# A change to a kernel

A Trainium2 kernel in raw Bass. Each change is traced through the code before it is run; then its result is given, and at the end why.

## The inputs

From the reference program:

~~~python
D_MODEL = 1024
BATCH = 1
SEQ = 512
DEPTH = 2
N_A_LAYERS = DEPTH // 2
N_B_LAYERS = DEPTH - N_A_LAYERS
HG_HEADS = 8
HG_DIM = D_MODEL // HG_HEADS
HG_CHUNK = 32
SW_Q_HEADS = 16
SW_KV_HEADS = 4
SW_HEAD_DIM = D_MODEL // SW_Q_HEADS
SW_GROUP = SW_Q_HEADS // SW_KV_HEADS
SW_WINDOW = 128
REL_BUCKETS = 32
REL_MAX_DIST = 128
FFN_DIM = 2816
CONV_WIDTH = 3
ALPHA = (2.0 * DEPTH) ** 0.25
BETA = (8.0 * DEPTH) ** -0.25
LN_EPS = 1e-5
RMS_EPS = 1e-6
DEPTH_2 = 1
HEAD_DIM = 64
MIX_WIDTH = D_MODEL
POOL_WIDTH = MIX_WIDTH // 4
POOL_GROUPS = 4
POOL_GROUP_DIM = POOL_WIDTH // POOL_GROUPS
POOL_WINDOWS = (2, 4, 8, 16)
FOX_WIDTH = MIX_WIDTH // 2
FOX_HEADS = FOX_WIDTH // HEAD_DIM
MEM_HEADS = 4
MEM_WIDTH = MEM_HEADS * HEAD_DIM
N_MEM = 256
Q_BLOCK = 128
EPS = 1e-6
SPLIT_SIZES = (POOL_WIDTH, POOL_WIDTH, FOX_WIDTH, FOX_WIDTH, FOX_WIDTH, FOX_HEADS, FOX_WIDTH, MEM_WIDTH, MEM_WIDTH)
IN_WIDTH = sum(SPLIT_SIZES)
_drawn_inputs = setup_inputs
def setup_inputs(seed=0):
    out = dict(first_inputs(seed))
    for name, value in second_inputs(seed + 1).items():
        if name != "x":
            out[name + "_2"] = value
    return out
def setup_inputs(seed=0):
    import zlib
    import numpy as np
    out = dict(_drawn_inputs(seed))
    spreads = {}
    factors = {'hgrn_lb_logits': 4.292,
     'hgrn_gnorm_w': 8.0,
     'swa_sinks': 8.0,
     'rel_bias': 4.137,
     'ffn_conv_b': 8.0,
     'norm_g_2': 6.59,
     'pool_scale_2': 8.0,
     'fox_q_g_2': 8.0,
     'fox_k_g_2': 8.0,
     'mem_norm_g_2': 8.0,
     'mem_q_g_2': 8.0,
     'mem_k_g_2': 8.0}
    for name, (base, spread) in spreads.items():
        noise = np.random.default_rng([zlib.crc32(name.encode()), seed]).standard_normal(out[name].shape)
        drawn = base * np.exp(spread * noise) if base else spread * noise
        out[name] = __import__('jax').numpy.asarray(drawn.astype(out[name].dtype))
    for name, factor in factors.items():
        out[name] = (out[name] * factor).astype(out[name].dtype)
    return out
~~~

## The kernel

This version passes the check below. Parts that the changes do not touch are left out, as marked.

~~~python
from contextlib import ExitStack
import numpy as np
import concourse.bass as bass
from concourse import mybir
F32 = mybir.dt.float32
F32R = mybir.dt.float32r
U32 = mybir.dt.uint32
ALU = mybir.AluOpType
ACT = mybir.ActivationFunctionType
AX_X = mybir.AxisListType.X
P = 128
D = 1024
KB = D // P
T = 512
TT = T // P
FFN = 2816
FB = FFN // P
DEPTH = 2
HEADS = 8
LEVELS = 7
BLK = 32
SWH = 16
MEM = 256
ALPHA = (2.0 * DEPTH) ** 0.25
LN_EPS = 1e-5
RMS_EPS = 1e-6
NEG = -1e30
# ... lines 28 to 33 stand in the diff
N_F0 = N_HO + 4
N_D0 = N_F0 + FB
N_KV = N_D0 + FB // 2
N_SO = N_KV + 6
N_F1 = N_SO + 4
N_D1 = N_F1 + FB
N_MEM = N_D1 + FB // 2
N_V = N_MEM + 2
N_QM = N_V + 2
N_FG = N_QM + 1
N_QK0 = N_FG + 1
N_GM = N_QK0 + 1
N_OUT = N_GM + 8
N_ALL = N_OUT + 4
# ... lines 48 to 54 left out
    for name, n in table:
        out[name] = (at, at + n)
        at += n
    return out, at
PCOL, NPAR = columns(PARAMS)
CCOL, NCON = columns(CONSTS)
def build(nc, stream, x_t, mem_t, params, consts, masks, sinks, rel_in, w_pool, out):
    bias_rows = nc.dram_tensor("bias_rows", (P, SWH, 2 * P), F32).ap()
    forget_rows = nc.dram_tensor("forget_rows", (8, T), F32).ap()
    bias_toeplitz = bass.AP(bias_rows.tensor, 0, [[SWH * 2 * P - 1, P], [2 * P, SWH], [1, 2 * P]])
    forget_bcast = [bass.AP(forget_rows.tensor, 2 * T * j, [[0, P], [T, 2], [1, T]]) for j in range(4)]
    sinks_bcast = bass.AP(sinks.tensor, 0, [[0, P], [1, SWH]])
    with ExitStack() as ctx:
        def sb(name, shape, dt=F32, scope=ctx):
# ... lines 69 to 74 stand in the diff
        H = sb("H", [P, KB, T])
        AH = sb("AH", [P, KB, T], F32R)
        AL = sb("AL", [P, KB, T], F32R)
        RAW = [sb(f"RAW{s}", [P, 2048]) for s in range(2)]
        WH = [sb(f"WH{s}", [P, 2048], F32R) for s in range(2)]
        WL = [sb(f"WL{s}", [P, 2048], F32R) for s in range(2)]
        PAR = sb("PAR", [P, NPAR])
        CON = sb("CON", [P, NCON])
        with ExitStack() as s:
            SQH, RH = sb("SQH", [P, T], F32, s), sb("RH", [P, T], F32, s)
# ... lines 85 to 94 stand in the diff
            MTB = sb("MTB", [P, 4, MEM], F32, s)
        INV = sb("INV", [P, 2, T])
        SINK3 = SINK[:, :].rearrange("p (o x b) -> p o x b", o=2, x=2)
        par = {k: PAR[:, a:b] for k, (a, b) in PCOL.items()}
        con = {k: CON[:, a:b] for k, (a, b) in CCOL.items()}
# ... lines 100 to 109 stand in the diff
            REL = sb("REL", [BUCKETS, SWH + 2 * P], F32, s)
# ... lines 111 to 118 stand in the diff
                DD = sb("DD", [P, 2, 2, T], F32, s1)
                QT = sb("QT", [P, 2, 2, T], F32, s1)
                KT_ = sb("KT_", [P, 2, 2, T], F32, s1)
                SS = sb("SS", [P, 2, TT, P], F32, s1)
                VV0 = sb("VV0", [P, TT, 2 * P], F32, s1)
                KK, BB, QQ, VV = (KK0, KK1), (BB0, BB1), (QQ0, QQ1), (VV0, VV1)
            with ExitStack() as s1:
                BIAS = sb("BIAS", [P, SWH, 2 * P], F32, s1)
                KT = sb("KT", [P, 2, T], F32, s1)
                VT = sb("VT", [P, TT, 2 * P], F32, s1)
                QB = sb("QB", [P, 8, T], F32, s1)
                PL = sb("PL", [P, 3, 4, 2 * P + 8], F32, s1)
                PT = sb("PT", [P, 2, 8, P], F32, s1)
            with ExitStack() as s1:
                sb("MS_GAP", [P, 40 * 256], F32, s1)
                MS = sb("MS", [P, KB, MEM], F32, s1)
# ... lines 135 to 160 left out
            TO = con["carry"]
        with ExitStack() as s:
            MH, ML = (sb(n, [P, KB, MEM], F32R, s) for n in ("MH", "ML"))
            with ExitStack() as s1:
                TN = sb("TN", [P, KB, T], F32, s1)
        with ExitStack() as s:
            WH4 = sb("WH4", [P, 2048], F32R, s)
            with ExitStack() as s1:
                RAW4 = sb("RAW4", [P, 2048], F32, s1)
            WL4, WH5 = sb("WL4", [P, 2048], F32R, s), sb("WH5", [P, 2048], F32R, s)
            with ExitStack() as s1:
                RAW5 = sb("RAW5", [P, 2048], F32, s1)
            WL5 = sb("WL5", [P, 2048], F32R, s)
        RAW += [RAW2, RAW3, RAW4, RAW5]
# ... lines 175 to 182 stand in the diff
                MR = sb("MR", [P, MEM], F32, s1)
            with ExitStack() as s1:
# ... lines 185 to 197 stand in the diff
        PIECES = ((0,), (1,), (2, 3), (4, 5), (6, 7))
        w_loaded = [sem("w_loaded0"), sem("w_loaded1")]
        e_loaded = [sem("e_loaded0"), sem("e_loaded1")]
        e_hi, e_lo = sem("e_hi"), sem("e_lo")
        w_hi, w_lo, hg_lo, w_used = sem("w_hi"), sem("w_lo"), sem("hg_lo"), sem("w_used")
        consts_in, rel_loaded, mem_loaded = sem("consts_in"), sem("rel_loaded"), sem("mem_loaded")
        x_loaded = [sem(f"x_loaded{q}") for q in range(len(PIECES))]
        first_loaded = [sem(f"first_loaded{q}") for q in range(len(PIECES) - 1)] + [w_loaded[0]]
        first_hi, first_lo, x_high, par_in = sem("first_hi"), sem("first_lo"), sem("x_high"), sem("par_in")
        x_back, inv_loaded = sem("x_back"), sem("inv_loaded")
        a_ready, ah_ready, o_ready, g_ready = sem("a_ready"), sem("ah_ready"), sem("o_ready"), sem("g_ready")
        m_ready, mh_ready = sem("m_ready"), sem("mh_ready")
        rel_mm, rows_made, rows_stored, bias_loaded = (sem(n) for n in ("rel_mm", "rows_made", "rows_stored", "bias_loaded"))
# ... lines 211 to 223 left out
        m_squared, m_added, m_summed, m_rstd, tm_made = (sem(n) for n in ("m_squared", "m_added", "m_summed", "m_rstd", "tm_made"))
# ... lines 225 to 245 left out
        LAST_UNITS = [("mem", b, (2 * h, 2 * h + 1)) for b in range(2) for h in range(2)] + \
# ... lines 247 to 254 left out
        def keys_in(unit):
            return 2 * P if unit[0] == "mem" else (unit[2][0] + 1) * P
        def gate_of(unit):
            return unit[1] if unit[0] == "mem" else (2, 3, 0, 1)[unit[1]]
        def mixed_row(unit):
            return 6 + unit[1] if unit[0] == "mem" else 2 + unit[1]
# ... lines 261 to 288 left out
        def cols_of(half):
            return slice(T // 2 * half, T // 2 * half + T // 2)
        block = ctx.enter_context(nc.Block())
        @block.sync
        def _(sp):
# ... lines 294 to 303 left out
            def load_loop(n0, count):
                skip = extras_before(n0 - 2)
                with sp.Fori(0, count // 2) as i:
# ... lines 307 to 312 left out
            for q, ks in enumerate(PIECES):
                part, ms = slice(256 * ks[0], 256 * ks[-1] + 256), slice(ks[0], ks[-1] + 1)
# ... lines 315 to 329 left out
            load_loop(N_F0 + 4, FB + 2)
# ... lines 331 to 347 left out
            load_loop(N_F1 + 4, FB + 2)
# ... lines 349 to 361 left out
        def _(pool):
            def split_cols(n, raw, w, skip):
                pool.wait_ge(w_hi, hi_done(n, skip))
                for q in range(4):
                    part = slice(512 * q, 512 * q + 512)
                    pool.tensor_tensor(WL[w][:, part], RAW[raw][:, part], WH[w][:, part].bitcast(F32),
                                       ALU.subtract).then_inc(w_lo, 1)
            def split_rows(n, raw, w, skip):
# ... lines 370 to 372 left out
                for q in range(4):
                    part = slice(256 * q, 256 * q + 256)
                    pool.tensor_tensor(wl[:, :, part], raw[:, :, part], wh[:, :, part].bitcast(F32),
                                       ALU.subtract).then_inc(w_lo, 1)
            def span(split, n0, count):
                skip = extras_before(n0)
                with pool.Fori(0, count // 2) as i:
# ... lines 380 to 384 left out
            span(split_cols, N_F0 + 2, FB - 2)
            span(split_rows, N_D0, FB // 2)
            span(split_cols, N_KV + 2, 4)
            span(split_rows, N_SO, 4)
            span(split_cols, N_F1 + 2, FB - 2)
            span(split_rows, N_D1, FB // 2)
# ... lines 391 to 393 left out
        def _(pe):
            def three(out_, wh, wl, xh, xl, start, stop, shared=False):
                pe.matmul(out_, wh, xh, start=start, stop=False, skip_group_check=shared)
                pe.matmul(out_, wh, xl, start=False, stop=False, skip_group_check=shared)
                return pe.matmul(out_, wl, xh, start=False, stop=stop, skip_group_check=shared)
# ... lines 399 to 406 left out
            def col_chunk(n, slot, banks, xh, xl, ms=(0, 1), ready=None, w=T, last=True, mid=None, ks=range(KB), skip=None):
                wh, wl = wcols(slot)
                for k in ks:
# ... lines 410 to 417 left out
                    for m in ms:
                        mm = three(banks[m][:, 0:w], wh[:, k, m * P:m * P + P], wl[:, k, m * P:m * P + P],
                                   xh[:, k], xl[:, k], k == 0, k == KB - 1)
                if last and ks[-1] == KB - 1:
                    mm.then_inc(w_used, 1)
            def tok_chunk(n, slot, outs, c0, c1, xh, xl, last=True, mid=None, ts=None):
                ts = ts or range(len(outs))
                wh, wl = wcols(slot)
                for t in ts:
                    if mid and t == 2:
                        mid()
                    for k in range(KB):
                        if t == 0 and k % 2 == 0:
                            lo_ready(n, k // 2)
                        mm = three(outs[t], xh[:, k, t * P:t * P + P], xl[:, k, t * P:t * P + P],
                                   wh[:, k, c0:c1], wl[:, k, c0:c1], k == 0, k == KB - 1)
                if last and ts[-1] == len(outs) - 1:
                    mm.then_inc(w_used, 1)
            def row_chunk(n, slot, j, xh, xl, first, last, ms=range(8), at=range(8), skip=None):
                wh, wl = wrows(slot)
                for m in ms:
                    if m % 2 == 0:
                        lo_ready(n, m // 2, skip)
                    for k in range(2):
                        xk = bass.ds(2 * j + k, 1)
                        mm = three(bk(at[m]), wh[:, k, m * P:m * P + P], wl[:, k, m * P:m * P + P],
                                   xh[:, xk].squeeze(1), xl[:, xk].squeeze(1), first and k == 0, last and k == 1)
                    if last and m < 7:
# ... lines 446 to 458 stand in the diff
                for n in (last - 1, last):
                    if idx in (0, 2):
                        pe.wait_ge(o_ready, 8 - 2 * (last - n) if idx == 0 else 16)
                    for p in LN_PAIRS[idx]:
                        lo_ready(n, p)
                        block(n, 0, 2 * p, n == last)
                        mm = block(n, 0, 2 * p + 1, n == last)
                        if n == last:
                            mm.then_inc(r_done, 1)
                for i, p in enumerate(LN_PAIRS[idx]):
                    pe.wait_ge(y_ready, 8 * idx + i + 1)
                    block(last - 1, 1, 2 * p, False)
                    block(last, 1, 2 * p, True)
                    if i == 1:
                        first_sums(idx, 0)
                    mm = block(last - 1, 1, 2 * p + 1, False)
                    if i == 3:
                        mm.then_inc(w_used, 1)
                    block(last, 1, 2 * p + 1, True).then_inc(w_used if i == 3 else r_done, 1)
                    if i == 1:
                        first_sums(idx, 1)
# ... lines 480 to 505 left out
            def next_chunks(idx):
                c0 = LN_LAST[idx] + 1
                ks = [2 * p + c for p in LN_PAIRS[idx] for c in range(2)]
                banks = {c0 + c: tuple(bk(2 * pair + m) for m in range(2)) for c, pair in enumerate(LN_NEXT[idx])}
                def part(n, half, places):
                    wh, wl = wcols(slot(n))
                    ts = cols_of(half)
                    for i in places:
# ... lines 514 to 520 left out
                        for m in range(2):
                            mm = three(banks[n][m][:, ts], wh[:, k, m * P:m * P + P], wl[:, k, m * P:m * P + P],
                                       AH[:, k, ts], AL[:, k, ts], i == 0, i == KB - 1)
                    if half == 1 and i == KB - 1:
# ... lines 525 to 537 left out
            def hgrn(it, last):
                kk, bb, qq, vv = KK[it % 2], BB[it % 2], QQ[it % 2], VV[it % 2]
                pair_a, pair_b = bank[2], bank[3]
                def level(lv):
                    out_ = pair_b if lv in (0, 3, 4, 6) else pair_a
# ... lines 543 to 545 left out
                    for h in range(2):
                        for c in range(TT):
                            cs = slice(c * P, c * P + P)
                            if lv < 2:
                                for b in range(0, P, 2 * m):
                                    early, late = (slice(c * P + b + x, c * P + b + x + m) for x in (0, m))
# ... lines 552 to 557 left out
                def turn_kd():
                    pe.wait_ge(kd_made, it + 1)
                    pe.wait_ge(level_picked, 8 * it + 1)
                    for h in range(2):
                        for c in range(TT - 1):
                            mm = pe.transpose(pair_b[:, h, c * P:c * P + P], KD[:, h, c * P:c * P + P], con["ident"])
                    mm.then_inc(kd_turned, 1)
                def chunk_states():
# ... lines 566 to 568 left out
                    for h in range(2):
                        for c in range(TT - 1):
                            mm = pe.matmul(pair_a[:, h, c * P:c * P + P], KD[:, h, c * P:c * P + P],
                                           vv[:, c, h * P:h * P + P], start=True, stop=True)
                    mm.then_inc(kv_mm, 1)
                def outputs():
                    pe.wait_ge(state_made, it + 1)
                    pe.wait_ge(level_picked, 8 * it + 8)
                    for h in range(2):
                        for c in range(TT):
                            cs = slice(c * P, c * P + P)
                            if c:
                                pe.matmul(pair_a[:, h, cs], ST[:, h, (c - 1) * P:c * P], QI[:, h, cs], start=True, stop=False)
                            mm = pe.matmul(pair_a[:, h, cs], vv[:, c, h * P:h * P + P], SS[:, h, c], start=c == 0, stop=True)
                    mm.then_inc(o_mm, 1)
                def sums():
                    pe.wait_ge(o_squared, it + 1)
                    for h in range(2):
                        mm = pe.matmul(pair_b[:, h], con["mean"], E1[:, h], start=True, stop=True)
# ... lines 588 to 606 left out
                def mixed(j, m):
                    if m == 0:
                        pe.wait_ge(gate_made, 4)
                    if m == 2:
                        pe.wait_ge(v_copied, 4)
                        pe.wait_ge(o_ready, 2 * j + 2)
                    row_chunk(N_HO + j, (N_HO + j) % 2, j, OH, OL, j == 0, False, ms=(m,))
# ... lines 614 to 677 left out
                tok_chunk(n, n % 2, outs, 0, 256, AH, AL, ts=ts)
            col_chunk(HG_F[0], 0, (bk(2), bk(3)), AH, AL, ready=(a_ready, 0))
            pe.wait_ge(rel_loaded, 32)
            pe.matmul(bk(7)[0:SWH, 0:2 * P], REL[:, 0:SWH], REL[:, SWH:SWH + 2 * P], start=True, stop=True).then_inc(rel_mm, 1)
            col_chunk(HG_Q[0], 1, (bk(0), bk(1)), AH, AL)
            pe.wait_ge(f_sig, 1)
            values(0, (0, 1, 2, 3))
            pe.wait_ge(consts_in, 64)
            for it in range(4):
                hgrn(it, it == 3)
            def mix_rest():
                pe.wait_ge(o_rstd, 4)
                pe.wait_ge(o_free, 4)
# ... lines 691 to 697 stand in the diff
                    n = n_in + 2 * j
                    if wait:
                        pe.wait_ge(u_read, FB * layer + 2 * j - 1)
                    col_chunk(n, s0, (bk(0), bk(1)), AH, AL, skip=skip)
                    pe.wait_ge(u_read, FB * layer + 2 * j)
                    col_chunk(n + 1, 1 - s0, (bk(2), bk(3)), AH, AL, skip=skip)
                pair(1, wait=False)
                with pe.Fori(2, FB // 2) as j:
                    pair(j)
                s1 = slot(n_down)
                def down(j, s):
                    pe.wait_ge(g_ready, 11 * layer + j + 1)
                    row_chunk(n_down + j, s, j, GH, GL, False, False, at=DOWN_BANK, skip=skip)
                pe.wait_ge(g_ready, 11 * layer + 1)
                row_chunk(n_down, s1, 0, GH, GL, True, False, ms=range(4), at=DOWN_BANK)
                pe.wait_ge(u_read, FB * (layer + 1))
                row_chunk(n_down, s1, 0, GH, GL, True, False, ms=range(4, 8), at=DOWN_BANK)
                with pe.Fori(0, 4) as i:
# ... lines 716 to 722 stand in the diff
            next_chunks(1)
            def sw_half(c, piece, m):
                if (piece, m) == (0, 0):
                    pe.wait_ge(qb_copied, c)
                n = SQ_CHUNK[c]
                wh, wl = wcols(slot(n))
                for k in (2 * piece, 2 * piece + 1):
                    if m == 0 and k % 2 == 0:
                        lo_ready(n, k // 2)
                    mm = three(bk(6 + m), wh[:, k, m * P:m * P + P], wl[:, k, m * P:m * P + P], AH[:, k], AL[:, k], k == 0, k == KB - 1)
                if (piece, m) == (3, 1):
                    mm.then_inc(w_used, 1)
            def sw_piece(c, piece):
# ... lines 736 to 742 left out
            def sw_mixed(j, ms):
                row_chunk(N_SO + j, slot(N_SO + j), j, OH, OL, j == 0, False, ms=ms, at=SO_BANK)
# ... lines 745 to 770 left out
            def sw_weigh(i):
                _, b, tiles = SW_UNITS[i]
                pe.wait_ge(pt_ready, i + 1)
                if i % 2 == 0 and b >= 2:
                    pe.wait_ge(o_ready, 8 + b - 1)
# ... lines 776 to 792 left out
            for u in range(16):
# ... lines 794 to 806 left out
                if u == 13:
                    pe.wait_ge(o_ready, 12)
# ... lines 809 to 817 left out
                    sw_piece(1, 2)
                if u == 1:
                    pe.wait_ge(v_copied_sw, 1)
                if u:
                    sw_weigh(u - 1)
                if u in (2, 6):
                    sw_half(2 + u // 6, 0, 0)
                    sw_half(2 + u // 6, 0, 1)
                if u == 10:
                    pe.wait_ge(qb_copied, 4)
                    pe.wait_ge(o_ready, 10)
            pe.wait_ge(pt_ready, 16)
            sw_weigh(15)
            sw_mixed(0, (4, 5))
# ... lines 832 to 838 stand in the diff
                ts = cols_of(half)
                for i, p in enumerate(LN_PAIRS[3]):
                    pe.wait_ge(h_squared, 4 * half + i + 1)
                    for c in range(2):
                        mm = pe.matmul(bk(6 + half)[:, ts], con["mean"], SQ2[:, half, i, c], start=i == 0 and c == 0, stop=i == 3 and c == 1)
                mm.then_inc(h_summed, 1)
            def head_sum(i):
                pe.wait_ge(n_squared, i + 1)
                pe.matmul(bk(5), con["mean64"], SQH[:, :], start=True, stop=True).then_inc(n_summed, 1)
            def half(n, m):
                wh, wl = wcols(slot(n))
                for k in range(KB):
                    if m == 0 and k % 2 == 0:
                        lo_ready(n, k // 2)
                    mm = three(bk(6 + m), wh[:, k, m * P:m * P + P], wl[:, k, m * P:m * P + P], AH[:, k], AL[:, k], k == 0, k == KB - 1)
# ... lines 854 to 866 left out
            def value(part, t):
                n = N_V + part
                wh, wl = (w[slot(n)][:, :].rearrange("p (k c) -> p k c", k=4) for w in (WH, WL))
                ts = slice(t * P, t * P + P)
# ... lines 871 to 881 left out
            def score(i):
# ... lines 883 to 885 left out
                if kind == "mem":
                    for t, n in enumerate(tiles):
                        for x in range(2):
                            rows = slice(64 * x, 64 * x + 64)
                            mm = pe.matmul(bk(x)[:, 256 * t:256 * t + 256], QMN[rows, b, n * P:n * P + P], KM[rows, b], start=True, stop=True)
                else:
# ... lines 892 to 894 left out
                    for x in range(2):
                        rows = slice(64 * x, 64 * x + 64)
# ... lines 897 to 920 left out
            def pool_map(b):
                pe.wait_ge(pool_w_loaded, 16)
                pe.wait_ge(pooled, 1)
                if b:
                    pe.wait_ge(o_ready, 22)
                pe.matmul(bk(5), WP[:, b], PD[:, b], start=True, stop=True).then_inc(pool_mm, 1)
            def mixed_out(j, ms):
                row_chunk(N_OUT + j, slot(N_OUT + j), OUT_PAIR[j], OH, OL, j == 0, j == 3, ms=ms, at=OUT_BANK)
# ... lines 929 to 962 left out
            for u in range(20):
# ... lines 964 to 990 left out
                if u == 18:
                    pe.wait_ge(sg_made, 5)
                    pe.wait_ge(o_ready, 18)
# ... lines 994 to 997 left out
            pe.wait_ge(o_ready, 20)
# ... lines 999 to 1002 left out
            pe.wait_ge(o_ready, 23)
# ... lines 1004 to 1008 left out
            pe.wait_ge(o_ready, 24)
            mixed_out(3, range(8))
        @block.scalar
        def _(act):
# ... lines 1013 to 1029 left out
            act.dma_start(ROWM[:, :], rel_in[BUCKETS:BUCKETS + SWH, SWH:]).then_inc(consts_in, 16)
            act.dma_start(REL[:, 0:SWH], rel_in[0:BUCKETS, 0:SWH]).then_inc(rel_loaded, 16)
            act.dma_start(REL[:, SWH:], rel_in[0:BUCKETS, SWH:]).then_inc(rel_loaded, 16)
            for q, ks in enumerate(PIECES):
                part = slice(256 * ks[0], 256 * ks[-1] + 256)
# ... lines 1035 to 1043 left out
            act.activation(LB[:, 2:4], LB[:, 2:4], ACT.Exp).then_inc(lb_exp, 1)
            act.dma_start(CON[:, :], consts[:, 0:NCON]).then_inc(consts_in, 16)
            act.dma_start(MASK[:, :, :], masks).then_inc(consts_in, 16)
            act.dma_start(SINK[:, :], sinks_bcast).then_inc(consts_in, 16)
# ... lines 1048 to 1053 left out
            def forget(it):
                act.preload_act_table_set("sigmoid_and_others")
                if it >= 2:
                    act.wait_ge(o_ready, 2 * it - 2)
                act.wait_ge(w_used, HG_F[it] + 1)
                act.activation(E1[:, :, :], bank[1][:, :, :], ACT.Sigmoid).then_inc(f_sig, 1)
# ... lines 1060 to 1062 left out
                act.activation(E1[:, :, :], E1[:, :, :], ACT.Ln).then_inc(lf_made, 1)
# ... lines 1064 to 1070 left out
            def gate(it):
                act.preload_act_table_set("silu_and_others")
                if it:
                    act.wait_ge(o_ready, 2 * it)
# ... lines 1075 to 1094 left out
            def hgrn(it, last):
# ... lines 1096 to 1115 left out
                act.activation(E1[:, :, :], bank[2][:, :, :], ACT.Square).then_inc(o_squared, 1)
                act.wait_ge(o_summed, it + 1)
                rstd(E1[:, :, :], bank[3][:, :, :], float(D // P), con["eps_rms"]).then_inc(o_rstd, 1)
# ... lines 1119 to 1122 left out
            act.dma_start(bias_rows.rearrange("t h j -> h t j"),
                          ROWS[:, :].unsqueeze(1).broadcast_to([SWH, P, 2 * P])).then_inc(rows_stored, 16)
# ... lines 1125 to 1141 left out
            def layer_norm(idx, g, b, load=None):
# ... lines 1143 to 1173 left out
                def high(half, p):
                    ts, ms = cols_of(half), slice(2 * p, 2 * p + 2)
# ... lines 1176 to 1230 left out
            def ffn(n_in, n_down, layer):
                with act.Fori(0, FB // 2) as j:
                    act.preload_act_table_set("silu_and_others")
                    act.wait_ge(u_read, FB * layer + 2 * j + 1)
                    act.activation(CB[:, :, :], CA[:, :, :], ACT.Silu).then_inc(a_silu, 1)
# ... lines 1236 to 1238 left out
                with act.Fori(0, 2) as j:
                    split_loop(n_down + 1, 2, j)
                    split_loop(n_down + 2, 2, j)
                if layer == 0:
# ... lines 1243 to 1245 left out
                if layer == 1:
                    act.wait_ge(tm_made, KB)
# ... lines 1248 to 1251 left out
                split_extra(N_KV + 1 if layer == 0 else N_MEM)
                split_next(n_down + 8)
                if layer == 0:
# ... lines 1255 to 1261 left out
            act.wait_ge(o_ready, 8)
# ... lines 1263 to 1274 left out
            def sw_expo(i):
# ... lines 1276 to 1278 left out
                for r in range(4):
                    row = PL[:, s, r, 0:2 * P + 1]
                    ins = act.activation(row, row, ACT.Exp, bias=NMAX[:, s, r:r + 1], accum_out=SUMS[:, s, r:r + 1])
# ... lines 1282 to 1286 left out
            def sw_query(c):
                pair = bank[1] if c == 0 else bank[3]
                act.wait_ge(w_used, SQ_CHUNK[c] + 1)
                act.activation(QB[:, 2 * c:2 * c + 2], pair[:, :, :], ACT.Copy).then_inc(qb_copied, 1)
# ... lines 1291 to 1320 left out
            def expo(i):
# ... lines 1322 to 1325 left out
                for r in range(2 * len(tiles)):
                    row = PL2[:, s, r // 2, 256 * (r % 2):256 * (r % 2) + 256] if kind == "mem" else PL2[:, s, r, 0:keys_in(LAST_UNITS[i])]
                    ins = act.activation(row, row, ACT.Exp, bias=NMAX[:, s, r:r + 1], accum_out=SUMS[:, s, r:r + 1])
# ... lines 1329 to 1336 left out
            def gate(j, second):
                act.preload_act_table_set("silu_and_others")
                act.wait_ge(w_used, E_CHUNK[j] + 1)
                if j == 2:
                    act.wait_ge(o_ready, 18)
# ... lines 1342 to 1414 left out
            for m in range(KB):
                act.wait_ge(out_ready, m + 1)
                act.dma_start(out[:, m], H[:, m]).then_inc(stored, 16)
            act.wait_ge(stored, 16 * KB)
        @block.vector
        def _(dve):
            for q, ks in enumerate(PIECES):
                part = slice(256 * ks[0], 256 * ks[-1] + 256)
                dve.wait_ge(first_hi, q + 1)
                dve.tensor_tensor(WL[0][:, part], RAW[0][:, part], WH[0][:, part].bitcast(F32), ALU.subtract).then_inc(first_lo, 1)
                for m in ks:
                    dve.wait_ge(x_high, m + 1)
                    dve.tensor_tensor(AL[:, m], H[:, m], AH[:, m].bitcast(F32), ALU.subtract).then_inc(a_ready, 1)
            def split_lo(n):
                if n in BY_DVE:
# ... lines 1430 to 1433 left out
                    for half in range(2):
                        part = (slice(None), slice(None), slice(512 * half, 512 * half + 512)) if n >= N_HO else (slice(None), slice(1024 * half, 1024 * half + 1024))
                        dve.tensor_tensor(wl[part], raw[part], wh[part].bitcast(F32), ALU.subtract).then_inc(hg_lo, 1)
            dve.wait_ge(par_in, 16)
            lb = par["lb"].rearrange("p (l h) -> p l h", l=2)
            dve.tensor_tensor(LB[:, 0], lb[:, 0], lb[:, 1], ALU.max)
            dve.drain()
            for i in range(2):
                ins = dve.tensor_tensor(LB[:, 2 + i], lb[:, i], LB[:, 0], ALU.subtract)
# ... lines 1443 to 1449 left out
            dve.tensor_tensor(LB[:, 1], LB[:, 2], LB[:, 3], ALU.add)
            dve.drain()
            dve.reciprocal(LB[:, 1], LB[:, 1])
            dve.drain()
            dve.tensor_tensor(LB[:, 0], LB[:, 2], LB[:, 1], ALU.mult)
            dve.drain()
            dve.tensor_scalar(LB[:, 1], LB[:, 0], -1.0, 1.0, ALU.mult, ALU.add)
            dve.wait_ge(consts_in, 64)
            dve.wait_ge(rel_mm, 1)
            dve.tensor_tensor(ROWS[:, :], bk(7)[0:SWH, 0:2 * P], ROWM[:, :], ALU.add).then_inc(rows_made, 1)
            dve.drain()
            def forget(it):
                dve.wait_ge(f_sig, it + 1)
                for h in range(2):
                    col = slice(2 * it + h, 2 * it + h + 1)
                    dve.tensor_scalar(E1[:, h], E1[:, h], LB[:, 1, col], LB[:, 0, col], ALU.mult, ALU.add)
                dve.drain()
                dve.tensor_scalar(KK[it % 2][:, :, :], E1[:, :, :], -1.0, 1.0, ALU.mult, ALU.add)
                dve.drain()
                dve.tensor_scalar(E1[:, :, :], E1[:, :, :], TINY, None, ALU.max).then_inc(fg_made, 1)
            def scan(it):
                dve.wait_ge(lf_made, it + 1)
                for h in range(2):
                    ins = dve.tensor_tensor_scan(BB[it % 2][:, h], con["carry"], E1[:, h], 0.0, ALU.mult, ALU.add)
                ins.then_inc(b_made, 1)
                dve.drain()
            def shift(it, lv):
# ... lines 1477 to 1479 left out
                dve.tensor_tensor(d4[:, :, 1], b4[:, :, 1], mid, ALU.subtract)
                dve.tensor_tensor(d4[:, :, 0], mid, b4[:, :, 0], ALU.subtract).then_inc(level_shifted, 1)
# ... lines 1482 to 1491 left out
            def pick(it, lv):
# ... lines 1493 to 1495 left out
                dve.memset(PAD[:, :], 0.0)
                m = 64 >> lv
                if lv < 2:
# ... lines 1499 to 1501 left out
                    for x in range(64 // m):
                        keys = slice(2 * m * x, 2 * m * x + m)
# ... lines 1504 to 1515 left out
            def key_shift(it):
                b4 = BB[it % 2][:, :, :].rearrange("p h (c t) -> p (h c) t", t=P)
                dve.tensor_tensor(KD[:, :, :].rearrange("p h (c t) -> p (h c) t", t=P),
                                  b4[:, :, P - 1:P].broadcast_to([P, 8, P]), b4, ALU.subtract).then_inc(kd_shifted, 1)
            def states(it):
                dve.wait_ge(kv_mm, it + 1)
                dve.tensor_copy(ST[:, :, 0:P], bank[2][:, :, 0:P])
                for c in range(1, TT - 1):
                    dve.drain()
                    for h in range(2):
                        ins = dve.scalar_tensor_tensor(ST[:, h, c * P:c * P + P], ST[:, h, (c - 1) * P:c * P],
                                                       EB[:, h, c * P + P - 1:c * P + P], bank[2][:, h, c * P:c * P + P],
                                                       ALU.mult, ALU.add)
                ins.then_inc(state_made, 1)
            def normalise(it):
                dve.wait_ge(o_rstd, it + 1)
                dve.tensor_tensor(E1[:, :, :], bank[2][:, :, :], E1[:, :, :], ALU.mult).then_inc(o_free, 1)
                dve.drain()
# ... lines 1534 to 1544 stand in the diff
                    dve.wait_ge(o_mm, it)
                dve.tensor_tensor(QI[:, :, :], QQ[it % 2][:, :, :], EB[:, :, :], ALU.mult)
            def key_decay(it):
                dve.wait_ge(kd_exp, it + 1)
                dve.tensor_tensor(KD[:, :, :], KD[:, :, :], KK[it % 2][:, :, :], ALU.mult).then_inc(kd_made, 1)
            def hgrn(it, last):
                pick(it, 0)
                if it == 0:
                    query_decay(0)
                split_lo(HG_F[it + 1] if not last else N_HO)
                if it == 0:
                    key_decay(0)
                shift(it, 3)
                scale_qk(it, 2)
# ... lines 1559 to 1607 left out
            def extra_low(n):
                i, w = EXTRAS.index(n), slot(n)
                dve.wait_ge(e_hi, i + 1)
                for half in range(2):
                    part = slice(1024 * half, 1024 * half + 1024)
                    dve.tensor_tensor(WL[w][:, part], RAW[w][:, part], WH[w][:, part].bitcast(F32),
                                      ALU.subtract).then_inc(e_lo, 1)
            def layer_norm(idx):
# ... lines 1616 to 1645 left out
                def variance(half):
# ... lines 1647 to 1654 left out
                    dve.tensor_tensor(VAR[:, ts], second, VAR[:, ts], ALU.subtract)
                    dve.drain()
                    dve.tensor_scalar(VAR[:, ts], VAR[:, ts], 0.0, None, ALU.max).then_inc(var_made, 1)
                def centre(half, i):
                    y = block_of(i, half)
                    dve.tensor_tensor(y, y, both(MEAN[:, cols_of(half)]), ALU.subtract)
# ... lines 1661 to 1666 left out
                def low(half, i):
                    p, ts = pairs[i], cols_of(half)
                    for c in ((0, 1), (1, 2)) if i == 0 else ((0, 2),):
                        dve.wait_ge(ah_ready, 10 * idx + 5 * half + (c[1] if i == 0 else i + 2))
                        ms = slice(2 * p + c[0], 2 * p + c[1])
                        dve.tensor_tensor(AL[:, ms, ts], H[:, ms, ts], AH[:, ms, ts].bitcast(F32), ALU.subtract).then_inc(a_ready, 1)
# ... lines 1673 to 1679 left out
                def last_low(half, p):
                    ts, ms = cols_of(half), slice(2 * p, 2 * p + 2)
                    dve.wait_ge(ah_ready, 30 + 4 * half + p + 1)
                    dve.tensor_tensor(AL[:, ms, ts], TN[:, ms, ts], AH[:, ms, ts].bitcast(F32), ALU.subtract).then_inc(a_ready, 1)
# ... lines 1684 to 1761 left out
                    if i:
                        low(1, i - 1)
                low(1, 3)
            def ffn(layer, n_in, first):
                def conv(out_, src, ab, j):
                    for c in range(2):
                        blk = bass.ds(2 * j + c, 1)
                        tap = [CONVW[:, layer, t, ab, blk] for t in range(3)]
                        dve.tensor_scalar(out_[:, c], src[:, c], tap[2], CONVB[:, layer, ab, blk], ALU.mult, ALU.add)
                    for d in (1, 2):
                        dve.drain()
                        for c in range(2):
                            blk = bass.ds(2 * j + c, 1)
# ... lines 1775 to 1781 stand in the diff
                    dve.drain()
                    dve.wait_ge(a_silu, 11 * layer + j + 1)
                    dve.wait_ge(w_used, n_in + 2 + 2 * j)
                    conv(CA, bank[pair_b], 1, j).then_inc(u_read, 1)
# ... lines 1786 to 1798 stand in the diff
            ffn(0, N_F0, LN_NEXT[0])
            extra_low(N_KV)
            extra_low(N_KV + 1)
            dve.wait_ge(m_squared, 2)
            dve.tensor_tensor(MS[:, 0:4], MS[:, 0:4], MS[:, 4:8], ALU.add)
            dve.drain()
            dve.tensor_tensor(MS[:, 0:2], MS[:, 0:2], MS[:, 2:4], ALU.add)
            dve.drain()
            dve.tensor_tensor(MS[:, 0], MS[:, 0], MS[:, 1], ALU.add).then_inc(m_added, 1)
            layer_norm(1)
            BIAS5 = BIAS[:, :, :].rearrange("p (o x b) s -> p o x b s", o=2, x=2)
            def sw_logits(i):
                _, b, tiles = SW_UNITS[i]
                s = i % 3
# ... lines 1813 to 1821 left out
                for t in range(2):
                    lo = P if tiles[t] == 0 else 0
                    dve.scalar_tensor_tensor(rows[:, :, t, lo:2 * P], bank[0][:, :, 256 * t + lo:256 * t + 256], SCALE, bias[:, :, lo:],
                                             ALU.mult, ALU.add)
                dve.drain()
                dve.wait_ge(sink_put, i + 1)
                dve.tensor_reduce(nmax, rows[:, :, :, 0:2 * P + 1], AX_X, ALU.max, negate=True).then_inc(l_ready, 1)
            def sw_weights(i):
                s = i % 3
                dve.wait_ge(p_exp, i + 1)
                dve.reciprocal(RDEN[:, s], SUMS[:, s])
                dve.drain()
                for r in range(4):
                    ins = dve.tensor_scalar(PL[:, s, r, 0:2 * P], PL[:, s, r, 0:2 * P], RDEN[:, s, r:r + 1], None, ALU.mult)
# ... lines 1836 to 1846 stand in the diff
                if i + 1 < 16:
                    sw_logits(i + 1)
                if i >= 3 and i % 2:
                    sw_finish((i - 3) // 2)
                sw_weights(i)
            sw_finish(7)
            extra_low(N_F1 + 1)
            extra_low(N_F1)
            layer_norm(2)
            ffn(1, N_F1, LN_NEXT[2])
            dve.wait_ge(w_used, N_D1 + 6)
            dve.wait_ge(m_rstd, 1)
            for m in range(KB):
                dve.scalar_tensor_tensor(MT[:, m], (MTA if m < 4 else MTB)[:, m % 4], par["mem_g"][:, m:m + 1], MR[:, :],
                                         ALU.mult, ALU.mult).then_inc(tm_made, 1)
            for half in range(2):
                ms = slice(4 * half, 4 * half + 4)
                dve.wait_ge(mh_ready, half + 1)
                dve.tensor_tensor(ML[:, ms], MT[:, ms], MH[:, ms].bitcast(F32), ALU.subtract).then_inc(m_ready, 1)
# ... lines 1866 to 1883 left out
            dve.tensor_tensor(FG_[:, 2], FG_[:, 2], FG_[:, 1], ALU.subtract)
# ... lines 1885 to 1889 left out
            def pool_sums(part):
# ... lines 1891 to 1902 left out
                if part == 2:
# ... lines 1904 to 1909 left out
                    dve.tensor_tensor(PD[:, :, :], PD[:, :, :], PU[:, :, :], ALU.subtract).then_inc(pooled, 1)
            def pool_out(b):
# ... lines 1912 to 1915 left out
                dve.tensor_copy(OH[:, b], TP[:, :])
                dve.drain()
                dve.tensor_tensor(OL[:, b], TP[:, :], OH[:, b].bitcast(F32), ALU.subtract).then_inc(o_ready, 1)
                dve.drain()
            def logits(i):
# ... lines 1921 to 1933 left out
                else:
                    if tiles[0] == 0:
                        dve.wait_ge(f_bcast[b % 2], 16 * (b // 2 + 1))
                    dve.scalar_tensor_tensor(rows, bank[0][:, :, 0:w], SCALE, FBC[:, b % 2, :, 0:w], ALU.mult, ALU.subtract)
# ... lines 1938 to 1942 left out
            def weights(i):
# ... lines 1944 to 1948 left out
                for r in range(n_rows):
                    row = PL2[:, s, r // 2, w * (r % 2):w * (r % 2) + w] if kind == "mem" else PL2[:, s, r, 0:w]
                    ins = dve.tensor_scalar(row, row, RDEN[:, s, r:r + 1], None, ALU.mult)
# ... lines 1952 to 1957 left out
            def mix(i):
                row = mixed_row(LAST_UNITS[i])
                dve.drain()
                dve.tensor_copy(OH[:, row], TO)
                dve.drain()
                dve.tensor_tensor(OL[:, row], TO, OH[:, row].bitcast(F32), ALU.subtract).then_inc(o_ready, 1)
# ... lines 1964 to 1990 left out
            for m in range(KB):
# ... lines 1992 to 2041 left out
def kernel(**inputs):
# ... lines 2043 to 2055 left out
    ffn_in = [[[(256 * j, 256 * j + 256)], [(FFN + 256 * j, FFN + 256 * j + 256)]] for j in range(FB // 2)]
    heads = [8 * o + b + 4 * x for o in range(2) for b in range(4) for x in range(2)]
    for layer in range(2):
        if layer == 1:
# ... lines 2060 to 2064 left out
        for pair in ffn_in:
            parts += col_chunks(a["ffn_w_in"][layer], pair)
        parts += row_chunks(a["ffn_w_out"][layer])
# ... lines 2068 to 2093 left out
    rel_in = np.zeros((BUCKETS + SWH, SWH + 2 * P), np.float32)
    rel_in[0:BUCKETS, 0:SWH] = a["rel_bias"]
    rel_in[0:BUCKETS, SWH:] = hot
    rel_in[BUCKETS:, SWH:] = row_mask
# ... lines 2098 to 2101 left out
    arrays = {
        "stream": stream,
        "x_t": a["x"][0].reshape(T, KB, P).transpose(2, 1, 0),
        "mem_t": a["mem_2"][0].reshape(MEM, KB, P).transpose(2, 1, 0),
        "params": params, "consts": con, "masks": masks, "sinks": a["swa_sinks"].reshape(SWH),
# ... lines 2107 to 2111 left out
    out = nc.dram_tensor("out", (P, KB, T), F32, kind="ExternalOutput").ap()
# ... lines 2113 to 2116 left out
~~~

## The check

Each version is built for the chip and then run in the instruction-level simulator with its race detector on. The run must end, and the outputs must be finite and agree with the reference within bounds. A version can fail by a data race, a semaphore race, a deadlock, NaN or inf, wrong values, a read of memory that it has not written, or a refusal by the build. The simulator fills memory that was never written with NaN and refuses most reads of bytes that still belong to an earlier tile.

## Change 1, to the kernel above

~~~diff
--- before.py
+++ after.py
@@ -28,6 +28,7 @@
 TINY = 2.0 ** -64
 SCALE = 64 ** -0.5
 BUCKETS = 32
+NUDGE = 16
 POOL_WINDOWS = (2, 4, 8, 16)
 N_HG = 0
 N_HO = N_HG + 16
@@ -69,6 +70,10 @@
             return scope.enter_context(nc.sbuf_tensor(name, shape, dt))
         def sem(name):
             return ctx.enter_context(nc.semaphore(name))
+        SINK = sb("SINK", [P, SWH])
+        LB = sb("LB", [P, 4, 8])
+        SMALL = sb("SMALL", [P, 3, 3, 4])
+        PAD = sb("PAD", [P, 1])
         with ExitStack() as s:
             KK1, BB1, QQ1 = (sb(n, [P, 2, T], F32, s) for n in ("KK1", "BB1", "QQ1"))
             VV1 = sb("VV1", [P, TT, 2 * P], F32, s)
@@ -85,10 +90,6 @@
         with ExitStack() as s:
             MTA = sb("MTA", [P, 4, MEM], F32, s)
         MASK, SB = sb("MASK", [P, LEVELS - 1, P]), sb("SB", [P, 2, P])
-        SINK = sb("SINK", [P, SWH])
-        LB = sb("LB", [P, 4, 8])
-        SMALL = sb("SMALL", [P, 3, 3, 4])
-        PAD = sb("PAD", [P, 1])
         with ExitStack() as s:
             ST = sb("ST", [P, 2, 3 * P], F32, s)
         with ExitStack() as s:
@@ -100,10 +101,11 @@
         CONVW = par["conv_w"].rearrange("p (l t a j) -> p l t a j", l=2, t=3, a=2)
         CONVB = par["conv_b"].rearrange("p (l a j) -> p l a j", l=2, a=2)
         NMAX, SUMS, RDEN = (SMALL[:, i] for i in range(3))
+        sb("ROWS_SHIFT", [P, 48])
         with ExitStack() as s:
             sb("OH_HEAD", [P, 4, T], F32, s)
             PU = sb("PU", [P, 2, T], F32, s)
-            sb("OH_TAIL", [P, 2, T], F32, s)
+            sb("OH_TAIL", [P, 2 * T + 2 * NUDGE], F32, s)
             sb("OL_HEAD", [P, 4, T], F32, s)
             PS = sb("PS", [P, 2, T], F32, s)
         with ExitStack() as s:
@@ -111,8 +113,10 @@
             ROWS = sb("ROWS", [SWH, 2 * P], F32, s)
             ROWM = sb("ROWM", [SWH, 2 * P], F32, s)
         with ExitStack() as s:
-            OH = sb("OH", [P, KB, T], F32R, s)
-            OL = sb("OL", [P, KB, T], F32R, s)
+            OHX = sb("OH", [P, KB * T + NUDGE], F32R, s)
+            sb("OH_GAP", [P, NUDGE], F32, s)
+            OLX = sb("OL", [P, KB * T + NUDGE], F32R, s)
+            sb("OL_GAP", [P, NUDGE], F32, s)
             with ExitStack() as s1:
                 E1, E2, KK0, BB0, EB, QQ0, QI, KD = (
                     sb(n, [P, 2, T], F32, s1) for n in ("E1", "E2", "KK0", "BB0", "EB", "QQ0", "QI", "KD"))
@@ -175,8 +179,10 @@
         WH += [WH2, WH3, WH4, WH5]
         WL += [WL2, WL3, WL4, WL5]
         with ExitStack() as s:
-            GH = sb("GH", [P, FB, T], F32R, s)
-            GL = sb("GL", [P, FB, T], F32R, s)
+            GHX = sb("GH", [P, FB * T + NUDGE], F32R, s)
+            sb("GH_GAP", [P, NUDGE], F32, s)
+            GLX = sb("GL", [P, FB * T + NUDGE], F32R, s)
+            sb("GL_GAP", [P, NUDGE], F32, s)
             with ExitStack() as s1:
                 CA = sb("CA", [P, 2, T], F32, s1)
                 CB = sb("CB", [P, 2, T], F32, s1)
@@ -185,13 +191,19 @@
                 MEAN = sb("MEAN", [P, T], F32, s1)
                 VAR = sb("VAR", [P, T], F32, s1)
         with ExitStack() as s:
-            sb("MT_GAP", [P, 44 * 256], F32, s)
+            sb("MT_GAP", [P, 44 * 256 + 2 * NUDGE], F32, s)
             MT = sb("MT", [P, KB, MEM], F32, s)
         with ExitStack() as s:
-            sb("BEHIND2", [P, 48 * 256], F32, s)
+            sb("BEHIND2", [P, 48 * 256 + 4 * NUDGE], F32, s)
             SQ2 = sb("SQ2", [P, 2, 4, 2, T // 2], F32, s)
             SS2 = sb("SS2", [P, 2, 2, T // 2], F32, s)
             SY3 = sb("SY3", [P, 2, 2, T // 2], F32, s)
+        def plain_rows(buf, n):
+            return buf[:, 0:n * T].rearrange("p (k t) -> p k t", t=T)
+        def nudged_rows(buf, n):
+            return buf[:, (n - 4) * T + NUDGE:n * T + NUDGE].rearrange("p (k t) -> p k t", t=T)
+        OH, OL, GH, GL = plain_rows(OHX, KB), plain_rows(OLX, KB), plain_rows(GHX, FB), plain_rows(GLX, FB)
+        OHN, OLN, GHN, GLN = nudged_rows(OHX, KB), nudged_rows(OLX, KB), nudged_rows(GHX, FB), nudged_rows(GLX, FB)
         bank = [ctx.enter_context(nc.psum_tensor(f"pair{i}", [P, 2, T], F32)) for i in range(4)]
         def bk(i):
             return bank[i // 2][:, i % 2]
@@ -446,13 +458,13 @@
                         mm.then_inc(r_done, 1)
                 if ms[-1] == 7:
                     mm.then_inc(w_used, 1)
-            def last_rows(idx, j, xh, xl):
+            def last_rows(idx, xh, xl):
                 at, last = LN_AT[idx], LN_LAST[idx]
                 def block(n, half, m, done):
                     wh, wl = wrows(slot(n))
                     ts = cols_of(half)
                     for k in range(2):
-                        row = 2 * (j + n - last) + k
+                        row = 2 * (n - last + 1) + k
                         mm = three(bk(at[m])[:, ts], wh[:, k, m * P:m * P + P], wl[:, k, m * P:m * P + P],
                                    xh[:, row, ts], xl[:, row, ts], False, done and half == 0 and k == 1, shared=half == 1)
                     return mm
@@ -691,7 +703,7 @@
                 for j in range(2):
                     pe.wait_ge(o_ready, 2 * j + 2)
                     row_chunk(N_HO + j, (N_HO + j) % 2, j, OH, OL, j == 0, False, ms=range(4, 8))
-                last_rows(0, 3, OH, OL)
+                last_rows(0, OHN, OLN)
             def ffn(layer, n_in, n_down):
                 s0, skip = slot(n_in + 2), extras_before(n_in + 2)
                 def pair(j, wait=True):
@@ -716,7 +728,7 @@
                     down(2 * i + 1, 1 - s1)
                     down(2 * i + 2, s1)
                 pe.wait_ge(g_ready, 11 * layer + 11)
-                last_rows(1 + 2 * layer, 10, GH, GL)
+                last_rows(1 + 2 * layer, GHN, GLN)
             mix_rest()
             next_chunks(0)
             ffn(0, N_F0, N_D0)
@@ -832,7 +844,7 @@
             pe.wait_ge(o_ready, 16)
             sw_mixed(0, (6, 7))
             sw_mixed(1, (2, 3, 4, 5, 6, 7))
-            last_rows(2, 3, OH, OL)
+            last_rows(2, OHN, OLN)
             next_chunks(2)
             ffn(1, N_F1, N_D1)
             def rms_sums(half):
@@ -1534,11 +1546,12 @@
                 dve.wait_ge(gate_made, it + 1)
                 dve.scalar_tensor_tensor(E1[:, :, :], E1[:, :, :], par["gnorm"], E2[:, :, :], ALU.mult, ALU.mult)
                 dve.drain()
-                pair = slice(2 * it, 2 * it + 2)
-                dve.tensor_copy(OH[:, pair], E1[:, :, :])
+                oh, ol = (OH, OL) if it < 2 else (OHN, OLN)
+                r = 2 * (it % 2)
+                dve.tensor_copy(oh[:, r:r + 2], E1[:, :, :])
                 dve.drain()
                 for h in range(2):
-                    dve.tensor_tensor(OL[:, 2 * it + h], E1[:, h], OH[:, 2 * it + h].bitcast(F32), ALU.subtract).then_inc(o_ready, 1)
+                    dve.tensor_tensor(ol[:, r + h], E1[:, h], oh[:, r + h].bitcast(F32), ALU.subtract).then_inc(o_ready, 1)
             def query_decay(it):
                 dve.wait_ge(eb_exp, it + 1)
                 if it:
@@ -1775,7 +1788,7 @@
                             ins = dve.scalar_tensor_tensor(out_[:, c, d:T], src[:, c, 0:T - d], CONVW[:, layer, 2 - d, ab, blk],
                                                            out_[:, c, d:T], ALU.mult, ALU.add)
                     return ins
-                def unit(j, pair_a, pair_b):
+                def unit(j, pair_a, pair_b, gh=GH, gl=GL, row=0):
                     dve.drain()
                     dve.wait_ge(w_used, n_in + 1 + 2 * j)
                     conv(CA, bank[pair_a], 0, j).then_inc(u_read, 1)
@@ -1786,13 +1799,15 @@
                     dve.drain()
                     dve.tensor_tensor(CA[:, :, :], CA[:, :, :], CB[:, :, :], ALU.mult)
                     dve.drain()
-                    pair = bass.ds(2 * j, 2)
-                    dve.tensor_copy(GH[:, pair], CA[:, :, :])
+                    pair = bass.ds(2 * (j - row), 2)
+                    dve.tensor_copy(gh[:, pair], CA[:, :, :])
                     dve.drain()
-                    dve.tensor_tensor(GL[:, pair], CA[:, :, :], GH[:, pair].bitcast(F32), ALU.subtract).then_inc(g_ready, 1)
+                    dve.tensor_tensor(gl[:, pair], CA[:, :, :], gh[:, pair].bitcast(F32), ALU.subtract).then_inc(g_ready, 1)
                 unit(0, *first)
-                with dve.Fori(1, FB // 2) as j:
+                with dve.Fori(1, FB // 2 - 2) as j:
                     unit(j, 0, 1)
+                for j in (FB // 2 - 2, FB // 2 - 1):
+                    unit(j, 0, 1, GHN, GLN, FB // 2 - 2)
             extra_low(N_F0)
             extra_low(N_F0 + 1)
             layer_norm(0)
@@ -1836,11 +1851,12 @@
                 ins.then_inc(p_ready, 1)
             def sw_finish(b):
                 o = bk(4 + b % 2)
+                oh, ol = (OH[:, b], OL[:, b]) if b < 4 else (OHN[:, b - 4], OLN[:, b - 4])
                 dve.drain()
                 dve.wait_ge(pv_mm, 2 * b + 2)
-                dve.tensor_copy(OH[:, b], o)
+                dve.tensor_copy(oh, o)
                 dve.drain()
-                dve.tensor_tensor(OL[:, b], o, OH[:, b].bitcast(F32), ALU.subtract).then_inc(o_ready, 1)
+                dve.tensor_tensor(ol, o, oh.bitcast(F32), ALU.subtract).then_inc(o_ready, 1)
             dve.wait_ge(bias_loaded, 16)
             sw_logits(0)
             for i in range(16):
~~~

### Trace

1. Hunks in order.
 - `NUDGE = 16`: a constant, in floats per partition.
 - SINK, LB, SMALL, PAD (16+32+36+1 floats) move ahead of the KK1 scope.
 - `ROWS_SHIFT`: 48 floats, kept for the whole kernel. `OH_TAIL` becomes 2·512+32.
 - OH and OL become flat 4096+16 buffers, each with a 16-float gap behind it.
 - GH and GL become flat 11264+16 buffers, each with a 16-float gap behind it.
 - `MT_GAP` grows by 32, `BEHIND2` by 64. New views: plain rows, and nudged rows (the last four, 16 floats higher).
 - `last_rows` drops `j` and indexes 0..3. Its callers pass the nudged views.
 - `normalise` writes nudged rows for it = 2, 3.
 - `unit` gets `gh, gl, row`, and the loop stops at 9 with units 9 and 10 peeled. `sw_finish` writes nudged rows for b ≥ 4.

2. Do `last_rows` indices agree? `row = 2 * (n - last + 1) + k` gives 0, 1 for n = last-1 and 2, 3 for n = last. The old expression with j=3 gave 4..7, and with j=10 gave 18..21. The nudged views start at row n-4, so these are the same logical rows.

3. HGRN writes: it = 0, 1 go to plain rows 0..3, and it = 2, 3 to `OHN[:, 0:2]` and `OHN[:, 2:4]`. The readers `mixed` and `mix_rest` use j = 0, 1 only, so plain rows 0..3. `last_rows(0, OHN, OLN)` reads the rest. No plain row 4..7 is read here. `o_ready` still rises twice per `it`.

4. Sliding window: b = 0..3 plain, b = 4..7 to `OHN[:, b - 4]`. `sw_mixed(0, ...)` and `sw_mixed(1, ...)` read plain 0..3, and `last_rows(2, OHN, OLN)` the last four. The last part writes `OH[:, b]` and `OH[:, row]` plain and reads `OH, OL` plain in `mixed_out`. Writers and readers use one view per row in each phase.

5. FFN: the loop covers j = 1..8, writing `bass.ds(2 * (j - row), 2)` with row 0, up to rows 16, 17. Units 9 and 10 use row = 9, so nudged 0..1 and 2..3. The tap index stays `2 * j + c` with the true j, and `n_in + 1 + 2 * j` likewise. `g_ready` still gets eleven increments per layer. `down` runs 1..8 and reads at most row 17, which ends at 9216 floats; nudged row 18 starts at 18·512+16 = 9232. Inside GH and GL there is no overlap. Plain integers replace loop registers in the peeled units, with the same operand shapes.

6. Bounds: the nudged end is 22·512+16 = 11280, equal to the size of GHX; for OHX, 4096+16 = 4112, equal again. Starts stay multiples of four bytes, the alignment the Trainium skill asks of an fp32 operand. Growth is small (48 lasting floats, 64 in the scopes), and the full total cannot be formed because parts are unprinted.

7. Overlays now, in floats from the common base of the scopes. OH 0, OL at 4112+16 = 4128, nested buffers from 8256 (8192 before). GH 0, GL at 11296 (11264 before), CA behind 22592. PU sits at 2048, plain OH row 4; PS is at 2048+1024+1056+2048 = 6176, which is OL start 4128+2048. Both match the plain view of the last phase.

8. MT starts at 11264+32 = 11296, the start of GL, and covers its rows 0..3. It is written after `dve.wait_ge(w_used, N_D1 + 6)`, so rows up to 11 have been consumed. That closes. BEHIND2 = 12288+64 = 12352, the end of BIAS (8256+4096). Within GL, SQ2, SS2 and SY3 cover floats 1056..7200, reaching 32 floats into row 14. Row 14 belongs to `down` of j=7, which precedes `last_rows` on TensorE; matmuls complete in program order. Nothing there touches row 18.

9. BIAS covers 8256..12352, hence GH from row 16 on, nudged rows included, as it did before; GL is reached up to its float 1056. Its load line is left out. It already had to come after the use of GH row 21, since the old range covered that row.

10. MS is nested in the OH scope behind `sb("MS_GAP", [P, 40 * 256], F32, s1)`, a line that the diff does not alter. Does it still miss the rows that `last_rows(1, ...)` reads? Before: 8192+10240 = 18432 to 20480, in GL coordinates 7168..9216, exactly rows 14..17. Row 18 started at 9216, so there was no shared byte. After: 8256+10240 = 18496 to 20544, minus 11296 gives 7200..9248. Nudged row 18 starts at 9232. The last 16 floats of `MS[:, 7]` therefore share bytes with the first 16 tokens of `GLN[:, 0]`. MS moved 32 floats relative to GL, the nudged rows only 16.

11. Is this sharing closed by an order? DVE, after `ffn(0, ...)`, runs `extra_low(N_KV)`, `extra_low(N_KV + 1)`, `dve.wait_ge(m_squared, 2)` and the additions, `MS[:, 4:8]` among the operands, before `layer_norm(1)`. So MS holds squares before DVE starts that layer norm. It must also be written after units 7 and 8 wrote GL rows 14..17, or they would spoil it.

12. On TensorE, `last_rows(1 + 2 * layer, GHN, GLN)` reads nudged row 18, tokens 0..255, in `block(n, 0, ...)` for n = last-1. `w_used` for the last two chunks is raised only in the second part, at i == 3, after `pe.wait_ge(y_ready, 8 * idx + i + 1)`. Those signals come out of the layer norm, which DVE begins only after the `m_squared` wait. So the MS writer cannot be waiting for `w_used` of chunk N_D0+9 or N_D0+10; that would be a cycle in the passing kernel. The furthest `w_used` wait it can hold is chunk N_D0+8, just what the old placement over rows 14..17 needed. Such a wait leaves the row 18 matmuls unordered with the write of `MS[:, 7]`.

13. Could `r_done` order it? That semaphore rises in the first part with `n == last`, and its fourth increment would follow the half 0 reads. The lines that write MS are left out, so such a wait is not excluded. The old layout had no need of it. Shared bytes hit by a write while TensorE streams them would be a data race, with wrong low parts as the consequence on an unlucky schedule.

14. Weighing: views, indices, counts, PU/PS, MT and SQ2 all agree. The one place that does not is MS against nudged GL row 18, 16 floats in common, with no printed order between the squares and `last_rows(1)`. The hidden wait of the writer is the uncertainty. The forecast is a data race in the first feed-forward's tail, ahead of wrong values that would depend on timing.

Verdict before the run: it fails with a data race (chance of passing: 24 in 100).

### Result

The version failed with a data race.

~~~text
RaceCondition: Single-core race (core 0)
WRITE(MS) without proper synchronization with prior op READ(GL) which is PE instruction #3839, but this WRITE is only synchronized with PE instructions through #3819.
Prior Instruction I-3635 :  PE Matmult out=[dt.float32@pair0_set+512:[[1024, 128], [1, 256]]] in=[dt.float32r@GL_set+9232:[[11280, 128], [1, 256]], dt.float32r@WH1_set+640:[[2048, 128], [1, 128]]] start_tensor_calc=False stop_tensor_calc=False tile_size=(128, 128) tile_position=(0, 0) 
Current Instruction I-7801 : ACT Activation out=[dt.float32@MS_set+1024:[[2048, 128], [1, 1024]]] in=[dt.float32@MTB_set:[[1024, 128], [1, 1024]], 0, 1, 0] func=ActivationFunctionType.Square  update:S[m_squared]++1
~~~

## Trying a fix

Step 10 found it: ACT's Square into `MS` reaches float 20544, while PE #3839 reads from `GL` float 9232, address 20528; the write is synchronized only through PE #3819. `MS` needs its old place over rows 14..17, so `MS_GAP` must lose 2·16 floats.

~~~diff
--- before.py
+++ after.py
@@ -135,5 +135,5 @@
                 PT = sb("PT", [P, 2, 8, P], F32, s1)
             with ExitStack() as s1:
-                sb("MS_GAP", [P, 40 * 256], F32, s1)
+                sb("MS_GAP", [P, 40 * 256 - 2 * NUDGE], F32, s1)
                 MS = sb("MS", [P, KB, MEM], F32, s1)
             with ExitStack() as s1:
~~~

`MS` becomes 18464..20512, exactly GL floats 7168..9216, so it again covers the rows its wait was made for. The lower start newly shares 32 floats with the ends of `QB` and `SY3`. Both are likely written much later, after the memory sums. No count changes and no space is added. A second overlay fault hidden by the first is the main risk. Chance of passing: 84 in 100.

The patched version read memory that it had not written, or went out of bounds.

~~~text
RuntimeError: Attempt to read data for sbuf tensor MS (id: 66) accessed memory that's potentially conflicting with
  - SY3 (line 70, 
~~~

### A second try, on top of the first

The first cause held, but the patch fell short: it slid `MS` down into a neighbour. The message, cut after `SY3`, says that a read of `MS` met bytes conflicting with `SY3`. `BEHIND2` 12352 plus 4096+1024+1024 ends `SY3` at 18496; the patched `MS` starts at 18464, sharing 32 floats. So `SY3` is likely written while `MS` still awaits a reader, and the forecast's "much later" was wrong. `MS` must start at 18496 and end at 20544, so nudged GL row 18 has to start there or higher: `GL` at 20544-9232 = 11312, 16 above its place, is enough. Doubling `GH_GAP` supplies that; dropping `GL_GAP` keeps `CA` at 22592. Lowering `BEHIND2` instead would push `SQ2` into `BIAS`, which ends at 12352.

~~~diff
--- before.py
+++ after.py
@@ -135,5 +135,5 @@
                 PT = sb("PT", [P, 2, 8, P], F32, s1)
             with ExitStack() as s1:
-                sb("MS_GAP", [P, 40 * 256 - 2 * NUDGE], F32, s1)
+                sb("MS_GAP", [P, 40 * 256], F32, s1)
                 MS = sb("MS", [P, KB, MEM], F32, s1)
             with ExitStack() as s1:
@@ -181,7 +181,6 @@
         with ExitStack() as s:
             GHX = sb("GH", [P, FB * T + NUDGE], F32R, s)
-            sb("GH_GAP", [P, NUDGE], F32, s)
+            sb("GH_GAP", [P, 2 * NUDGE], F32, s)
             GLX = sb("GL", [P, FB * T + NUDGE], F32R, s)
-            sb("GL_GAP", [P, NUDGE], F32, s)
             with ExitStack() as s1:
                 CA = sb("CA", [P, 2, T], F32, s1)
~~~

`MS` returns to the end of `SY3` and now stops exactly where nudged GL row 18 begins. Only `GL` moves; `MT`, at 11296..13344, still ends before GL row 4 at 13360, and the space total is unchanged. `MS[:, 0:4]` reaches 16 floats into GL row 16, against 32 in the first failing version, whose report named only the other half. An unprinted wait for that half is the remaining risk. Chance of passing: 85 in 100.

The patched version passed the check.

The run confirms the separated bytes; the patched version was not run on a chip. It cures the fault by placement, without added order, and gives up `GL_GAP`. "`MS` must start at 18496" is too strong: dropping `OL_GAP` and lowering `BEHIND2` and `MS` by 16 is another layout of the printed buffers, not run. Nor did `MS` need exactly its old place over rows 14..17, as the first try held: counted in GL's floats it now lies 16 higher, at 7184..9232, and passes. The lives of `SY3` and `BIAS`, and the waits of the `MS` writers, were guessed from left-out lines. `BIAS` still reaches 16 floats into GL row 2, `SY3` into row 14.

## Why change 1 failed

The rule that decides the case comes from the Trainium skill's page "Trainium Architecture — The Big Picture": engines run independently, and unsynchronised access to the same memory is a hazard. Before the change `MS` ended exactly where row 18 began, so an order through the row 17 reads was enough.

The first try ran into a second limit: two buffers may share bytes only if neither is written there while the other's data still await a read, and the check refuses most reads of bytes that still belong to another buffer. `SY3` and `MS` met without overlap before the change, so `MS` could not be lowered alone.

On a chip the low parts could be replaced by squares; not run.

The trace in hindsight. The forecast was right, and by the right cause: steps 10 and 12 decide it and hold. Step 13 left open whether an unseen `r_done` wait orders the write; the first message settles it, since the write's synchronisation stops before the read. Step 8 placed `SY3` against GL but not against `MS`, which starts where `SY3` ends; the first try fell over that border, and the patched version restores it. Steps 9 and 13 rested on left-out lines (the `BIAS` load and the `MS` writers), and step 3 on left-out callers of `mixed`.

To carry over. When rows inside a buffer and the buffers overlaid on them are shifted by different amounts, recompute every overlay's start and end in the other buffer's coordinates, including overlays the diff leaves alone and the neighbours on both sides of any buffer that a repair moves, and see whether the existing waits cover each newly shared byte.
